# A change to a kernel

A Trainium2 kernel in raw Bass. Each change is traced through the code before it is run; then its result is given, and at the end why.

## The inputs

From the reference program:

~~~python
D_MODEL = 1024
BATCH = 1
SEQ = 512
DEPTH = 2
GRID_W = 64
NA_HEADS = 4
NA_HEAD_DIM = 64
NA_KH = 8
NA_KW = 16
NA_QB = 16
MLA_HEADS = 4
MLA_Q_LORA = 256
MLA_KV_LORA = 128
MLA_NOPE = 64
MLA_ROPE = 32
MLA_V = 64
GQA_HEADS = 8
GQA_KV_HEADS = 2
GQA_HEAD_DIM = 64
N_BRANCHES = 3
FFN_HIDDEN = -(-8 * D_MODEL // (3 * 256)) * 256
Q_BLOCK = 128
ROPE_THETA = 10000.0
AXIAL_THETA = 10000.0
NORM_EPS = 1e-6
N_MOD = 6
DEPTH_2 = 1
CHUNK = 64
EPS = 1e-6
D_A = D_MODEL
CONV_A = 3
D_B = D_MODEL
LRU_HEADS = 16
LRU_BW = D_B // LRU_HEADS
CONV_B = 4
LRU_C = 8.0
D_C = D_MODEL
RWKV_HEAD = 64
RWKV_HEADS = D_C // RWKV_HEAD
R_W = 64
R_A = 64
R_V = 32
R_G = 128
LNX_EPS = RWKV_HEAD * 1e-5
D_FF = 4 * D_MODEL
N_BRANCH = 3
COLS_A = 3 * D_A
COLS_B = 2 * D_B
COLS_GATE = N_BRANCH * D_MODEL
COLS_C = 3 * D_C + R_W + R_A + R_G
N_IN = COLS_A + COLS_B + COLS_GATE + COLS_C
_drawn_inputs = setup_inputs
def setup_inputs(seed=0):
    out = dict(first_inputs(seed))
    for name, value in second_inputs(seed + 1).items():
        if name != "x":
            out[name + "_2"] = value
    return out
def setup_inputs(seed=0):
    import zlib
    import numpy as np
    out = dict(_drawn_inputs(seed))
    spreads = {}
    factors = {'norm_mix_g': 5.019,
     'na_rpb': 4.078,
     'mla_q_norm_g': 8.0,
     'mla_kv_norm_g': 7.279,
     'gqa_q_norm_g': 8.0,
     'gqa_k_norm_g': 8.0,
     'merge_b_2': 8.0,
     'lru_conv_b_2': 8.0,
     'lru_ba_2': 172.362,
     'lru_bi_2': 64.0,
     'rwkv_w2_2': 8.0,
     'rwkv_a0_2': 5.005,
     'rwkv_a2_2': 4.858,
     'rwkv_lnx_g_2': 4.56,
     'rwkv_lnx_b_2': 33.58}
    for name, (base, spread) in spreads.items():
        noise = np.random.default_rng([zlib.crc32(name.encode()), seed]).standard_normal(out[name].shape)
        drawn = base * np.exp(spread * noise) if base else spread * noise
        out[name] = __import__('jax').numpy.asarray(drawn.astype(out[name].dtype))
    for name, factor in factors.items():
        out[name] = (out[name] * factor).astype(out[name].dtype)
    return out
~~~

## The kernel

This version passes the check below. Parts that the changes do not touch are left out, as marked.

~~~python
from contextlib import ExitStack, contextmanager
import numpy as np
import concourse.bass as bass
from concourse import mybir
ALU = mybir.AluOpType
ACT = mybir.ActivationFunctionType
AX_X = mybir.AxisListType.X
F32 = mybir.dt.float32
F32R = mybir.dt.float32r
P = 128
S = 512
D = 1024
KD = D // P
DEPTH = 2
# ... lines 15 to 31 left out
NA, GQA, MLA, STEPS_ATT = 0, 8, 24, 32
# ... lines 33 to 39 left out
FIRST = 6
# ... lines 41 to 44 left out
    def add(kind, n, steps, last=True):
# ... lines 46 to 78 left out
GATE_OF = {"na": "ga", "gqa": "gc", "mla": "gb"}
BRANCH_OF = {g: b for b, g in GATE_OF.items()}
def fills(s):
# ... lines 82 to 89 stand in the diff
    out, at = [], []
    for s in range(STEPS_ATT):
        for n, count in enumerate(fills(s)):
            at += [(s, n == 0)] * count
    out = [[] for _ in range(STEPS_ATT)]
# ... lines 95 to 107 left out
ROOT_OF = {14: 1, 8: 2, 10: 3, 6: 3, 7: 3, 11: 4, 12: 4, 13: 4}
ROOT_LAST = {14, 8, 7, 13}
R_LAYER = 6
# ... lines 111 to 116 left out
G_MORE = KD - FIRST
G_OUT = len(SLOTS)
G_GU, G_DOWN = G_OUT + KD, G_OUT + KD + 2 * KF
G_LAYER = G_DOWN + 3 * KD
# ... lines 121 to 129 left out
        for kind in kinds:
# ... lines 131 to 136 left out
        for kind in ("xb", "ca", "gb", "g0"):
            full(kind, m)
        small(("wa", "wi"), m, 256)
        for kind in ("xa", "ba", "g1", "g2"):
# ... lines 141 to 153 left out
P_LAYER = P_DOWN + KD
P_B2 = DEPTH * P_LAYER
P_M = 16
P_MIX = P_B2 + 2
# ... lines 158 to 163 left out
def modulation():
    due, after, starts, done = {}, [], {}, 0
    fill = [sum(fills(s)) for s in range(STEPS_ATT)]
    for p in range(FIRST, len(PRODS)):
        for s in range(STEPS_ATT):
# ... lines 169 to 175 stand in the diff
    for place, n, slot in places:
        due[place] = n
# ... lines 178 to 180 left out
        after[n] = max(after[n], after[n - 1])
# ... lines 182 to 203 left out
CH = 4
RATE = 0.6065306597126334
LNX_EPS = 64e-5
LEVELS = 6
# ... lines 208 to 212 left out
RW = ["LT", "L"] + [kind + str(lv) for lv in range(1, LEVELS) for kind in ("X", "T")]
RW.insert(RW.index("X3") + 1, "MT")
RW.insert(RW.index("X4") + 1, "GB")
RW.insert(RW.index("X5") + 1, "GK")
RW.insert(RW.index("GK") + 1, "T11")
# ... lines 218 to 224 stand in the diff
HALF_SWAP = list(range(16, 32)) + list(range(16))
class Count:
    def __init__(self, const=0, terms=()):
        self.const, self.terms = const, tuple(terms)
    def __add__(self, n):
        return Count(self.const + n, self.terms)
    def __sub__(self, n):
        return self + -n
    def at(self, var, coef):
        return Count(self.const, self.terms + ((var, coef),))
    def half(self):
        assert all(c % 2 == 0 for _, c in self.terms)
        return Count(self.const // 2, ((v, c // 2) for v, c in self.terms))
    def mod(self, n):
        assert all(c % n == 0 for _, c in self.terms)
        return self.const % n
    def value(self):
        out = self.const
        for v, c in self.terms:
            out = v * c + out
        return out
# ... lines 246 to 248 left out
        self.eng, self.sem, self.at, self.per_loop = eng, sem, Count(0), per_loop
# ... lines 250 to 270 left out
    mm(out, w_hi, r_hi, start=first, stop=False)
    mm(out, w_hi, r_lo, start=False, stop=False)
    return mm(out, w_lo, r_hi, start=False, stop=last)
def build(nc, x, c, weights, ada_b, vec1, rpb, vec2_in, vecx_in, tables1, out):
    dram_bias = nc.dram_tensor("bias_rows", (DEPTH * 4 * 15, NA_WIDE), F32, kind="Internal")
    dram_copies = nc.dram_tensor("bias_copies", (DEPTH, NA_COLS, BIAS_ROWS), F32, kind="Internal")
    with ExitStack() as ctx:
        def sb(name, shape, dt=F32, into=None):
            return (into or ctx).enter_context(nc.sbuf_tensor(name, shape, dt))
        def sem(name):
            return ctx.enter_context(nc.semaphore(name))
        ps = ctx.enter_context(nc.psum_tensor("ps", [P, 8, S], F32))
        ident = sb("ident", [P, P])
# ... lines 284 to 300 left out
        blk = sb("blk", [P, P])
# ... lines 302 to 344 left out
        with ExitStack() as r:
# ... lines 346 to 348 left out
            with ExitStack() as r2:
                xaR = sb("xaR", [P, 2, S], F32R, into=r2)
                xgR = sb("xgR", [P, 2, S], F32R, into=r2)
                uR = sb("uR", [P, 2, S], F32R, into=r2)
                kB, vB, rB, aB, gB, kkB, bnB, yB = (sb(n, [P, S], into=r2) for n in
                                                          ("kB", "vB", "rB", "aB", "gB", "kkB", "bnB", "yB"))
                msum = sb("msum", [P, S], into=r2)
                sg2 = sb("sg2", [P, 4, S], into=r2)
                mats = {n: sb("rw_" + n, [P, 2, CH, P], into=r2) for n in ("MT", "GB", "GK", "TT")}
                lt, xx, off = (sb("rw_" + n, [P, 2, CH, 64], into=r2) for n in ("LT", "X", "off"))
                tt = sb("rw_T", [P, 2, 2, CH, 64], into=r2)
# ... lines 360 to 366 stand in the diff
                us, sas = xx[:, 0, 0:2, :], xx[:, 0, 2:4, :]
                state = xx[:, 1].rearrange("p (b h) n -> p b (h n)", b=2)
                olds = off[:, 0, 0:2, :].rearrange("p h n -> p (h n)")
        with ExitStack() as r:
            sb("to_block2", [P, 2 * KD * W_M], into=r)
            mlpR = sb("mlpR", [P, 2, 16, S], F32R, into=r)
# ... lines 373 to 384 stand in the diff
        first_done = sem("first_done")
        m_full, m_rounded = sem("m_full"), sem("m_rounded")
# ... lines 387 to 399 left out
        bank_free = [sem("bank_free0"), sem("bank_free1")]
        part_ready = sem("part_ready")
        sq_ready, sq_used = sem("sq_ready"), sem("sq_used")
        root_ready, root_used, log_ready, gain_squared, mlp_summed = (
            sem(n) for n in ("root_ready", "root_used", "log_ready", "gain_squared", "mlp_summed"))
# ... lines 405 to 418 left out
        def evacuated(eng, p):
            eng.wait_ge(bank_free[p.mod(2)], ((p - p.mod(2)).half() + C_BANK + 1).value())
# ... lines 421 to 484 left out
        def _(act):
# ... lines 486 to 504 left out
            def square(src, q):
                act.wait_ge(sq_used, (q + (1 - 2 + C_UNIT)).value())
                A(sq[:, q.mod(2), :], src, ACT.Square).then_inc(sq_ready, 1)
# ... lines 508 to 512 left out
            def inverse_root(q, r, width, eps=0):
# ... lines 514 to 518 left out
                A(rs, rt, ACT.Exp, scale=-0.5).then_inc(root_ready, 1)
# ... lines 520 to 558 left out
            for l in range(DEPTH):
                Q, R, PR, TI = 24 * l, R_LAYER * l, P_LAYER * l, G_LAYER * l + G_MORE
# ... lines 561 to 572 left out
                def turn(j):
                    dst = (vt[:, 0], vt[:, 1], vna[:, 0:4], vna[:, 4:8], vt[:, 2], vt[:, 0], vt[:, 1])[j]
                    act.wait_ge(vt_turned, N_TURNS * l + j + 1)
                    before = ATT * l + (att(GQA) if j >= 5 else 0)
                    if before > 0:
                        act.wait_ge(pv_done, before)
                    A(dst.rearrange("p a n -> p (a n)"), ps[:, PT + j % 2, :], ACT.Copy).then_inc(vt_copied, 1)
# ... lines 580 to 592 stand in the diff
                            square(src, Count(Q + KD + NORMS[n]))
                        gain = {10: V_GQ, 11: V_GQ, 12: V_GQ, 13: V_GQ, 6: V_CQ, 7: V_CQ + 1}.get(n)
                        scale = 0.125 if n in (0, 1) else 1.0 if gain is None else lvec[:, gain:gain + 1]
# ... lines 596 to 600 left out
                        A(dst, src, ACT.Copy, scale=scale).then_inc(freed, 1)
                    elif kind == "q":
                        A(pj[0:96, n, :], ps[0:96, bank, :], ACT.Copy).then_inc(freed, 1)
                    elif kind == "k":
                        A(pj[0:64, 4 + n, :], ps[0:64, bank, :], ACT.Copy).then_inc(freed, 1)
                    elif kind == "v":
                        A(pj[:, (8, 16)[n], :], src, ACT.Copy).then_inc(freed, 1)
                    else:
# ... lines 609 to 612 left out
                        A(sg[:, j % 2, :], src, ACT.Tanh, scale=0.5).then_inc(freed, 1)
                def roots(t):
# ... lines 615 to 620 left out
                    if t == 7:
                        A(rt[:, 0:8], ps[:, SUM, 0:8], ACT.Sqrt, bias=epsb[:, 0:1], scale=1.0 / 64)
                        A(rt[:, 8:12], ps[:, SUM, 8:12], ACT.Sqrt, bias=epsb[:, 0:1], scale=1.0 / 256).then_inc(root_ready, 1)
                    else:
                        A(rt[:, 12:36], ps[:, SUM, 12:36], ACT.Sqrt, bias=epsb[:, 0:1], scale=1.0 / 64).then_inc(root_ready, 1)
# ... lines 626 to 678 left out
            Q0, R0, H0 = 24 * DEPTH + KD, R_LAYER * DEPTH + 1, 2 * KD * DEPTH
            for k in range(KD):
                if k == KD - 1:
                    log_and_exp()
                evacuated(act, Count(P_B2 - KD + k))
                act.wait_ge(sq_used, Q0 - KD + 2 * k - 1 + C_UNIT)
                A(sq[:, 0, :], xT[:, k, :], ACT.Square).then_inc(sq_ready, 2)
            act.wait_ge(sq_used, Q0 + KD + C_UNIT)
            act.wait_ge(root_used, R0)
            A(rt, ps[:, OB, :], ACT.Ln, bias=epsb[:, 3:4], scale=1.0 / D).then_inc(log_ready, 1)
            A(rs, ps[:, SUM, :], ACT.Ln, bias=epsb[:, 0:1], scale=1.0 / D).then_inc(log_ready, 1)
            logs.extend((R0 - 1, R0))
            act.wait_ge(log_ready, len(logs))
# ... lines 692 to 698 stand in the diff
                if k < len(tables):
                    act.dma_start(*tables[k]).then_inc(s_in2, 16)
            for j in range(2):
                act.wait_ge(tile_used, G_B2 + j + 1)
                A(shf[:, j, 3:S + 3], ps[:, PAIR + j, :], ACT.Copy).then_inc(bank_free[j], 1)
# ... lines 704 to 708 left out
            def take(kind, m, dst, func=ACT.Copy, **kw):
# ... lines 710 to 712 left out
                return A(dst, src, func, **kw).then_inc(bank_free[b], 1)
# ... lines 714 to 717 left out
            def take_part(kind, m, dst, mu, signal):
                mixed(act, kind, m)
                A(dst, ps[:, ACC + mix_bank(kind, m), :], ACT.Copy, scale=omu[:, m, mu:mu + 1]).then_inc(signal, 1)
# ... lines 721 to 730 left out
            def copy(m, what, dst, src):
                act.wait_ge(mat_out, len(COPIES) * m + COPIES.index(what) + 1)
                A(dst, src, ACT.Copy).then_inc(mat_in, 1)
            def root_k(m):
# ... lines 735 to 739 left out
                A(ps[:, K_ROOT, :], rt, ACT.Exp, scale=-0.5).then_inc(root_ready, 1)
# ... lines 741 to 752 left out
            for m in range(KD):
# ... lines 754 to 774 left out
                act.wait_ge(m_done, m + 1)
                take("ca", m, msum[:])
                act.wait_ge(mat_out, len(COPIES) * m + COPIES.index("off") + 1)
                A(flat(off[64:P, 0]), ps[64:P, 5, 0:256], ACT.Copy)
                A(flat(off[0:64, 1]), ps[0:64, 6, 0:256], ACT.Copy).then_inc(mat_in, 1)
# ... lines 780 to 788 left out
                act.wait_ge(mat_out, len(COPIES) * m + COPIES.index("x6") + 1)
                A(flat(off[64:P, 0]), ps[64:P, 2, 0:256], ACT.Copy)
                A(flat(off[0:64, 1]), ps[0:64, 2, 256:512], ACT.Copy).then_inc(mat_in, 1)
                A(sg2[:, 1, :], sg2[:, 1, :], ACT.Tanh, scale=-1.0).then_inc(lru_ex, 1)
                copy(m, "t6", mats["TT"][0:64, :, :, 64:P], ps[0:64, 2:4, 0:256].rearrange("p h (a n) -> p h a n", a=CH))
                copy(m, "btok", flat(btok), ps[:, 4, :])
                copy(m, "ktok", flat(ktok), ps[:, 5, :])
                for cc in range(CH):
                    act.wait_ge(u_psum, CH * m + cc + 1)
                    A(us.rearrange("p h n -> p (h n)"), ps[:, 2, 0:P], ACT.Copy).then_inc(u_sb, 1)
                    act.wait_ge(sa_psum, CH * m + cc + 1)
                    A(sas.rearrange("p h n -> p (h n)"), ps[:, 4, 0:P], ACT.Copy).then_inc(sa_sb, 1)
                    if cc == 1:
# ... lines 802 to 811 stand in the diff
                take("g2", m, sg2[:, 0, :], ACT.Tanh, bias=vec(half2, W_MB + 2), scale=0.5)
                inverse_root(Count(Q0 + 9 + 2 * m), Count(R0 + 2 + 2 * m), 64, 2)
# ... lines 814 to 818 left out
            Q1, R1 = Q0 + 8 + 2 * KD, R0 + 1 + 2 * KD
            for k in range(KD):
                if k == KD - 1:
                    log_and_exp()
                evacuated(act, Count(P_OUT2 + k))
                square(xT[:, k, :], Count(Q1 + k))
                A(hR[:, 0, k, :], xT[:, k, :], ACT.Copy, scale=gs[:, 1, k:k + 1]).then_inc(h_rounded, 1)
            act.wait_ge(mlp_summed, 1)
            A(rt, ps[:, SUM, :], ACT.Ln, bias=epsb[:, 0:1], scale=1.0 / D).then_inc(log_ready, 1)
# ... lines 828 to 830 left out
            A(rs, rt, ACT.Exp, scale=-1.0).then_inc(root_ready, 1)
            def relu_of(hh, i, u, bank):
                act.wait_ge(mlp_ready, Count(u - 2 + C_UNIT + 1).at(hh, 16).at(i, 4).value())
                act.wait_ge(tile_used, Count(G_MLP + u + 1).at(hh, 32).at(i, 4).value())
                A(relu[:, u % 2, :], ps[:, bank + u % 2, :], ACT.Relu).then_inc(relu_ready, 1)
# ... lines 836 to 843 left out
        def _(pe):
            MM = nc.tensor.matmul
            def claim(p, before_last=False):
                b = p.mod(2)
                if p.const in (FIRST, FIRST + 1) and not p.terms:
                    evacuated(pe, p - FIRST)
                elif p.const in BEHIND_PAIR and not p.terms:
                    pe.wait_ge(bank_free[b], ((p - 2 - b).half() + C_BANK).value())
                else:
                    pe.wait_ge(bank_free[b], ((p - b).half() + (C_BANK - (1 if before_last else 0))).value())
                return ACC + b
            def weight(slot, part, col, width=P, rows=P):
                return wR[0:rows, slot, part, col:col + width]
            def need_tile(t):
                pe.wait_ge(tile_ready, (t + 1).value())
                return t.mod(RING)
# ... lines 860 to 912 left out
            def last_sums(q):
                pe.wait_ge(sq_ready, (q + KD).value())
                MM(ps[:, SUM, :], ones[:], sq[:, (q + (KD - 1)).mod(2), :], start=False, stop=True).then_inc(sq_used, 1)
# ... lines 916 to 921 left out
            def steps_of(t, p, ks, r_hi, r_lo, signal, col=0, width=P, before_last=False):
                slot, bank = need_tile(Count(t)), claim(Count(p), before_last)
                for n, k in enumerate(ks):
# ... lines 925 to 927 left out
                    if n == len(ks) - 1:
                        mm.then_inc(signal, 1)
# ... lines 930 to 934 left out
            for l in range(DEPTH):
                Q, R, PR, TI = 24 * l, R_LAYER * l, P_LAYER * l, G_LAYER * l + G_MORE
                H = 2 * KD * l
                if l == 0:
                    pe.wait_ge(vec_done, 1)
                    warm(WARM)
                    sum_squares(Count(Q), Count(R), KD, ones)
                    warm(2 * BUSY)
# ... lines 943 to 952 stand in the diff
                        t, signal = TI + slot, tile_used if last else part_ready
                        if kind == "in":
                            yield from steps_of(t, PR + p, range(KD), h_hi, h_lo, signal)
                        elif kind in ("ga", "gb", "gc"):
                            yield from steps_of(t, PR + p, range(KD), h_hi, h_lo, signal)
                        elif kind == "q":
                            pe.wait_ge(lat_ready, 3 * l + 3)
                            slot_, bank = need_tile(Count(t)), claim(Count(PR + p))
                            for k in range(2):
                                col = k * 192 + (n % 2) * 96
                                mm = three_passes(MM, ps[0:96, bank, :], weight(slot_, 0, col, 96), weight(slot_, 1, col, 96),
                                                  oT[:, 0, 2 + k, :], oT[:, 1, 2 + k, :], k == 0, k == 1)
                                if k == 1:
# ... lines 966 to 978 stand in the diff
                        else:
                            pe.wait_ge(ot_used, ATT * l + {"na": att(GQA), "gqa": att(MLA), "mla": ATT}[kind])
                            ks = {"na": (0, 1), "gqa": (4, 5, 6, 7), "mla": (2, 3)}[kind]
                            yield from steps_of(t, PR + p, ks, o_hi, o_lo, signal)
                def turn(j):
                    tile, half = TURNS[j]
                    evacuated(pe, Count(PR + {4: 0, 5: 1, 15: PIDX["in", 15], 8: PIDX["v", 0], 16: PIDX["v", 1]}[tile]))
# ... lines 986 to 992 left out
                def sum_tile(t):
                    q = Count(Q + KD + NORMS[t])
                    pe.wait_ge(root_ready, R + ROOT_OF[t])
                    pe.wait_ge(sq_ready, (q + 1).value())
                    src = sq[:, q.mod(2), :]
                    if t not in COMPACT:
                        MM(ps[:, SUM, :], (blk if t == 14 else ones)[:], src, start=True, stop=True).then_inc(sq_used, 1)
# ... lines 1000 to 1003 left out
                    one, of_heads = ones[:, 0:1], blk[:, 0:P:64]
# ... lines 1005 to 1012 left out
                def scores(s):
# ... lines 1014 to 1017 left out
                    elif GQA <= s < MLA and b == 0:
                        pe.wait_ge(rope_ready, 5 * l + (s - GQA) // 4 + 2)
                    elif s >= MLA and b == 0:
                        pe.wait_ge(mla_ready, 2 * l + (s - MLA) // 4 + 1)
# ... lines 1022 to 1145 left out
            Q0, R0, H0 = 24 * DEPTH + KD, R_LAYER * DEPTH + 1, 2 * KD * DEPTH
# ... lines 1147 to 1153 left out
            def mix_dense():
                for p, (kind, m, _, slot, last) in enumerate(MIX):
                    t, signal = G_B2 + slot, tile_used if last else part_ready
                    if kind == "w":
                        slot_, _ = need_tile(Count(t)), claim(Count(P_MIX + p))
# ... lines 1159 to 1168 left out
                    elif kind in ("g", "wa", "wi"):
                        col, src = {"g": (1, xgR), "wa": (0, uR), "wi": (1, uR)}[kind]
                        slot_, bank = need_tile(Count(t)), claim(Count(P_MIX + p), kind == "g")
# ... lines 1172 to 1253 left out
            def turn_tokens(bank, src):
                for cc in range(CH):
                    mm = nc.tensor.transpose(ps[:, bank, cc * P:(cc + 1) * P], src[:, cc * P:(cc + 1) * P], ident[:])
                return mm
            fill(16)
            sum_tile(Q0 + 8, R0 + 1)
            for m in range(KD):
                fill(21)
                pe.wait_ge(prep_ready, m + 1)
                lt_blocks().then_inc(mat_ready, 1)
                pe.wait_ge(y_sb, m) if m else None
                l_blocks().then_inc(mat_ready, 1)
                fill(7)
                for lv in range(1, LEVELS):
                    used(m, "T%d" % (lv - 1) if lv > 1 else "L")
                    x_blocks().then_inc(mat_ready, 1)
                    if lv == 3:
                        copied(m, "off")
                        pe.wait_ge(k_scaled, m + 1)
                        whole(kB, kkB).then_inc(mat_ready, 1)
                    elif lv == 4:
                        used(m, "MT")
                        pe.wait_ge(r_scaled, m + 1)
                        whole(aB, rB).then_inc(mat_ready, 1)
                    elif lv == 5:
# ... lines 1279 to 1285 stand in the diff
                            for h in range(2):
                                rows_ = slice(64 * h, 64 * h + 64)
                                mm = MM(ps[half_of(1 - h), 5 + h, 64 * cc:64 * cc + 64], aB[rows_, cc * P:cc * P + 64],
                                        kkB[rows_, cc * P + 64:cc * P + P], start=True, stop=True)
                        mm.then_inc(mat_out, 1)
                        fill(2)
                        pe.wait_ge(bn_in, m + 1)
                        pe.wait_ge(root_ready, R0 + 2 + 2 * m)
                        MM(ps[:, SUM, :], blk[:], bnB[:], start=True, stop=True).then_inc(bn_sum, 1)
# ... lines 1295 to 1297 left out
                    if lv < LEVELS - 1:
                        t_blocks().then_inc(mat_ready, 1)
                    else:
                        last_t11().then_inc(mat_ready, 1)
                        last_turned().then_inc(mat_ready, 1)
# ... lines 1303 to 1308 left out
                mm.then_inc(mat_out, 1)
# ... lines 1310 to 1316 left out
                mm.then_inc(mat_out, 1)
                turn_tokens(4, aB).then_inc(mat_out, 1)
                used(m, "GK")
                turn_tokens(5, kB).then_inc(mat_out, 1)
# ... lines 1321 to 1328 left out
                u_of_v(0, True).then_inc(u_psum, 1)
                for cc in range(CH):
                    old, cols = state[:, cc % 2, :], slice(cc * P, (cc + 1) * P)
                    if cc:
                        pe.wait_ge(st_sb, 3 * m + cc)
                        MM(ps[:, 2, 0:P], kkB[:, cols], old, start=False, stop=True).then_inc(u_psum, 1)
                        MM(ps[:, 5, cols], old, rB[:, cols], start=True, stop=False)
                    fill(1)
                    pe.wait_ge(u_sb, CH * m + cc + 1)
# ... lines 1338 to 1340 left out
                    mm.then_inc(sa_psum, 1)
# ... lines 1342 to 1347 left out
                    if cc < CH - 1:
                        for h in range(2):
                            MM(ps[half_of(h), 6, 0:64], ktok[:, cc, half_of(h)], vtok[:, cc, half_of(h)], start=True, stop=False)
                    pe.wait_ge(sa_sb, CH * m + cc + 1)
                    if cc < CH - 1:
                        for h in range(2):
                            mm = MM(ps[half_of(h), 6, 0:64], btok[:, cc, half_of(h)], sas[:, h, :], start=False, stop=True)
                        mm.then_inc(st_psum, 1)
                    for h in range(2):
                        mm = MM(ps[half_of(h), 5, cols], sas[:, h, :], mats["GB"][:, h, cc, :], start=False, stop=True)
                    if cc < CH - 1:
# ... lines 1359 to 1366 stand in the diff
                    fill(1)
                if m < KD - 1:
                    sum_tile(Q0 + 10 + 2 * m, R0 + 3 + 2 * m)
# ... lines 1370 to 1374 left out
            pe.wait_ge(m_done, KD)
            first = [(need_tile(Count(G_OUT2 + u)), claim(Count(P_OUT2 + u))) for u in range(2)]
            for u in range(2):
                merge_steps(u, *first[u], range(KD - 1))
            pe.wait_ge(m_done, KD + 1)
# ... lines 1380 to 1385 left out
            def sum_of_merged():
                pe.wait_ge(root_used, R1 + 1)
                pe.wait_ge(acc_ready, 2 * DEPTH + 1)
                MM(ps[:, SUM, :], ones[:], tmp, start=True, stop=True).then_inc(mlp_summed, 1)
            for hh in range(2):
# ... lines 1391 to 1397 left out
                for u in range(KD):
                        bank = claim(Count(P_MLP + 24 * hh + 16 + u))
                        for t in range(2):
                            if u == 0:
                                pe.wait_ge(mlp_ready, 8 * t + 8 + C_UNIT + 16 * hh)
# ... lines 1403 to 1411 left out
        def _(dve):
            V = nc.vector
            v = Steps(dve, vec_done, STEPS, passed)
            for b in range(2):
                dve.sem_inc(bank_free[b], C_BANK)
# ... lines 1417 to 1530 left out
            for l in range(DEPTH):
                Q, R, PR, TI = 24 * l, R_LAYER * l, P_LAYER * l, G_LAYER * l + G_MORE
# ... lines 1533 to 1752 left out
                for j in range(KF):
                    t, p, bank = Count(TI + G_GU + 2 * j), Count(PR + P_GU + 2 * j), ACC if j else PAIR
                    dve.wait_ge(up_tanh, j + 1 + KF * l)
                    V.scalar_tensor_tensor(tmp, tg[:, j % 2, :], 1.0, ps[:, bank, :], ALU.add, ALU.mult).then_inc(bank_free[0], 1)
                    evacuated(dve, p)
                    dve.wait_ge(tile_used, (t + 2).value())
                    V.scalar_tensor_tensor(hf, ps[:, bank + 1, :], 0.5, tmp, ALU.mult, ALU.mult).then_inc(bank_free[1], 1)
# ... lines 1760 to 1793 left out
            Q0, R0, H0 = 24 * DEPTH + KD, R_LAYER * DEPTH + 1, 2 * KD * DEPTH
            TT, TS, STT = V.tensor_tensor, V.tensor_scalar, V.scalar_tensor_tensor
            dve.sem_inc(m_done, 1)
            dve.sem_inc(mlp_ready, C_UNIT)
# ... lines 1798 to 1801 left out
            dve.wait_ge(root_ready, R0)
            norm(H0, 0, 0, rt)
            dve.wait_ge(root_ready, R0 + 1)
            first_root = mats["GK"][:].rearrange("p h a n -> p (h a n)")[:, 0:S]
            v(V.tensor_copy(first_root, rs))
            v.sync()
            dve.sem_inc(root_used, 1)
            dve.wait_ge(s_in2, 64)
            v(TS(half2[:], vec2[:], 0.5, None, ALU.mult))
            v(TS(omu[:], vec2[:, :, 0:3], -1.0, 1.0, ALU.mult, ALU.add))
            v(V.memset(shf[:, :, 0:3], 0.0))
            v(V.memset(dB[:, :, 0:1], 0.0))
            v.sync()
            dve.sem_inc(vec2_ready, 1)
            def shift(dst, j, mu, signal, count):
                v(TT(tmp, shf[:, j, 2:S + 2], shf[:, j, 3:S + 3], ALU.subtract))
                v.sync()
                STT(dst, tmp, mu, shf[:, j, 3:S + 3], ALU.mult, ALU.add).then_inc(signal, 1)
                dve.wait_ge(signal, count.value())
# ... lines 1821 to 1839 left out
            def masked(m, what, dst, src, mask, signal=True):
                dve.wait_ge(mat_ready, len(RW) * m + RW.index(what) + 1)
                ins = TT(dst, src, mask, ALU.mult)
                return ins.then_inc(mat_used, 1) if signal else v(ins)
            def of_heads(bank):
                return ps[:, bank:bank + 2, 0:256].rearrange("p h (a n) -> p h a n", n=64)
            def four_banks(first, h_step):
                flat = ps[:, 2:6, :].rearrange("p b n -> p (b n)")[:, first:first + 2 * h_step]
                return flat.rearrange("p (h n) -> p h n", h=2)[:, :, 0:256].rearrange("p h (a n) -> p h a n", n=64)
            def heads_mask(n):
                return cm[:, n, :].unsqueeze(1).unsqueeze(1).broadcast_to([P, 2, CH, 64])
            def eight(ap):
                return ap.rearrange("p h a n -> p (h a) n")
            def whole_mask(m, what, n):
                src = ps[:, 5:7, :].rearrange("p h (a n) -> p (h a) n", n=P)
                masked(m, what, eight(mats[what][:]), src, lev[:, n, :].unsqueeze(1).broadcast_to([P, 8, P]))
            def shift_in(kind, m, slot, dst, mu):
                mix_freed(dve, kind, m)
                STT(dst, shf[:, slot, 2:S + 2], vec2[:, m, mu:mu + 1], dst, ALU.mult, ALU.add).then_inc(shifted, 1)
            def shift_from(kind, m, dst, mu, signal):
                dve.wait_ge(signal, m + 1)
                b = mix_bank(kind, m)
                ins = STT(dst[:, 1:S], ps[:, ACC + b, 0:S - 1], vec2[:, m, mu:mu + 1], dst[:, 1:S], ALU.mult, ALU.add)
# ... lines 1863 to 1879 stand in the diff
                v(STT(y, y, vec2[:, m, W_LB:W_LB + 1], bnB[:], ALU.add, ALU.add))
                v.sync()
                TT(y, y, gB[:], ALU.mult).then_inc(g_used, 1)
# ... lines 1883 to 1889 stand in the diff
            def low_half(m):
                dve.wait_ge(m_full, m + 1)
                dve.wait_ge(m_rounded, m + 1)
                STT(mR[:, 1, m, :], msum[:], 0.5, mR[:, 0, m, :], ALU.mult, ALU.subtract).then_inc(m_done, 1)
                dve.wait_ge(m_done, m + 2)
            for j, dst in enumerate((aB, gB)):
                evacuated(dve, Count(P_B2 + j))
# ... lines 1897 to 1903 left out
            dve.wait_ge(x_hi, 2)
            TT(xgR[:, 1, :], gB[:], xgR[:, 0, :], ALU.subtract).then_inc(xin_ready, 1)
# ... lines 1906 to 1911 stand in the diff
            dve.wait_ge(sp_exp, 1)
            V.tensor_scalar(sp[:, 2, :], sp[:, 1, :], 1.0, None, ALU.add).then_inc(sp_w, 1)
            conv = e2[:].rearrange("p a n -> p (a n)")[:, 0:S]
            ch = lambda b: b.rearrange("p (a n) -> p a n", a=CH)
            for m in range(KD):
# ... lines 1917 to 1932 left out
                TT(dB[:], dB[:], mid[:].unsqueeze(2).broadcast_to([P, CH, P + 1]), ALU.subtract).then_inc(d_ready, 1)
                mix_freed(dve, "a", m)
                v(TS(ps[:, K_FACTOR, :], aB[:], vec(half2, W_KA), col(k1), ALU.mult, ALU.add))
                dve.wait_ge(root_ready, R0 + 2 + 2 * m)
                v(STT(ps[:, KK, :], kB[:], vec(vec2, W_KK), ps[:, K_ROOT, :], ALU.mult, ALU.mult))
                v.sync()
                dve.sem_inc(root_used, 1)
                v(STT(ps[:, A_KK, :], aB[:], 1.0, ps[:, KK, :], ALU.add, ALU.mult))
                v(TT(kB[:], kB[:], ps[:, K_FACTOR, :], ALU.mult))
                v.sync()
                dve.wait_ge(e_ready, m + 1)
                v(STT(ch(aB[:]), ch(ps[:, A_KK, :]), 0.5, e2[:, :, 1:P + 1], ALU.mult, ALU.mult))
# ... lines 1945 to 1952 stand in the diff
                    rows_ = slice(64 * half, 64 * half + 64)
                    both = tt[rows_].rearrange("p t h a n -> p (t h a) n")
                    ins = TT(both, both, ident[rows_, 64 * half:64 * half + 64].unsqueeze(1).broadcast_to([64, 16, 64]), ALU.add)
                    if half:
                        ins.then_inc(mat_used, 1)
# ... lines 1958 to 1964 left out
                for lv in range(1, LEVELS):
# ... lines 1966 to 1973 left out
                    elif lv == 2:
                        v(STT(hf, shf[:, 1, 2:S + 2], vec(vec2, W_CW + 2), hf, ALU.mult, ALU.add))
                        v.sync()
                        STT(hf, shf[:, 1, 3:S + 3], vec(vec2, W_CW + 3), hf, ALU.mult, ALU.add).then_inc(shifted, 1)
# ... lines 1978 to 1984 left out
                    if lv < LEVELS - 1:
                        dve.wait_ge(mat_ready, len(RW) * m + RW.index("T%d" % lv) + 1)
                        both = tt[:].rearrange("p t h a n -> p t h (a n)")
                        src = ps[:, 2:5, :].rearrange("p b n -> p (b n)").rearrange("p (t c n) -> p t c n", t=2, c=3)
                        TT(both, src[:, :, 0:3:2, :], both, ALU.add).then_inc(mat_used, 1)
                    else:
                        dve.wait_ge(mat_ready, len(RW) * m + RW.index("T11") + 1)
                        first = lambda h, n: (tt[n:n + 64, 0, h].rearrange("p a n -> p (a n)"), ps[n:n + 64, 2, 0:256])
                        v(TT(first(0, 64)[0], first(0, 64)[1], first(0, 64)[0], ALU.add))
                        TT(first(1, 0)[0], first(1, 0)[1], first(1, 0)[0], ALU.add).then_inc(mat_used, 1)
                        dve.wait_ge(mat_ready, len(RW) * m + RW.index("T%d" % lv) + 1)
# ... lines 1996 to 1998 left out
                        TT(tt[0:64, 0, 0], src[64:P, 1], tt[64:P, 1, 1], ALU.add).then_inc(mat_used, 1)
                        v(V.memset(state[0:64, :, 64:P], 0.0))
                        v(V.memset(state[64:P, :, 0:64], 0.0))
                    if lv == 1:
                        v(TT(decay[:, 0:CH - 1], e1[:, 0:CH - 1, P], e2[:, 1:CH, 0], ALU.mult))
                        STT(bnB[:], rB[:], vec(vec2, W_RK), kB[:], ALU.mult, ALU.mult).then_inc(bn_in, 1)
# ... lines 2005 to 2010 left out
                    elif lv == 3:
                        dve.wait_ge(bn_sum, m + 1)
                        TT(bnB[:], vB[:], ps[:, SUM, :], ALU.mult).then_inc(bn_used, 1)
# ... lines 2014 to 2024 left out
                def lru_scale():
# ... lines 2026 to 2028 left out
                    STT(sg2[:, 1, :], tmp, 1.0, sg2[:, 1, :], ALU.add, ALU.mult).then_inc(lq_ready, 1)
                def lru_scan():
# ... lines 2031 to 2038 left out
                    TT(hf, tmp, yB[:], ALU.mult).then_inc(gelu_used, 1)
                    dve.wait_ge(gelu_used, m + 1)
                def conv_in():
# ... lines 2042 to 2044 left out
                    STT(shf[:, 0, 3:S + 3], msum[:], 1.0, ps[:, ACC + b, :], ALU.mult, ALU.mult).then_inc(bank_free[b], 1)
# ... lines 2046 to 2050 left out
                    STT(conv, shf[:, 0, 3:S + 3], vec(vec2, W_CA + 2), conv, ALU.mult, ALU.add).then_inc(shifted, 1)
                    dve.wait_ge(shifted, 5 * m + 5)
                def conv_out():
                    mixed(dve, "ba", m)
                    b = mix_bank("ba", m)
                    TT(conv, conv, ps[:, ACC + b, :], ALU.mult).then_inc(bank_free[b], 1)
                    mix_freed(dve, "ba", m)
                    mix_freed(dve, "g0", m)
                    STT(msum[:], sg2[:, 0, :], 1.0, conv, ALU.add, ALU.mult).then_inc(agate_used, 1)
# ... lines 2060 to 2064 left out
                for cc in range(CH - 1):
# ... lines 2066 to 2070 left out
                    dve.wait_ge(st_psum, 3 * m + cc + 1)
                    for h in range(2):
                        rows_, at = slice(64 * h, 64 * h + 64), slice(64 * h, 64 * h + 64)
                        if cc:
                            ins = STT(new[rows_, at], ps[rows_, 6, 0:64], f[rows_], olds[rows_, at], ALU.mult, ALU.add)
                        else:
                            ins = TS(new[rows_, at], ps[rows_, 6, 0:64], f[rows_], None, ALU.mult)
                        if h:
                            ins.then_inc(st_sb, 1)
                        else:
                            v(ins)
                    dve.wait_ge(st_sb, 3 * m + cc + 1)
                    if cc == 0:
                        conv_in()
# ... lines 2085 to 2091 stand in the diff
                v(TT(msum[:], msum[:], hf, ALU.add))
                v.sync()
            finish_y(KD - 1)
            finish(KD - 1)
            low_half(KD - 1)
            def plain_residual(t, p, m_):
                dve.wait_ge(tile_used, (t + 1).value())
                xm = xT[:, bass.ds(m_, 1), :].rearrange("p a n -> p (a n)") if not isinstance(m_, int) else xT[:, m_, :]
                TT(xm, ps[:, ACC + p.mod(2), :], xm, ALU.add).then_inc(bank_free[p.mod(2)], 1)
            R1, Q1 = R0 + 1 + 2 * KD, Q0 + 8 + 2 * KD
            for u in range(KD):
# ... lines 2103 to 2106 left out
                STT(hR[:, 1, u, :], xT[:, u, :], gs[:, 1, u:u + 1], hR[:, 0, u, :], ALU.mult, ALU.subtract).then_inc(h_ready, 1)
            v.sync()
            dve.wait_ge(h_ready, H0 + 2 * KD)
            def scaled_residual(t, p, m_):
# ... lines 2111 to 2113 left out
                TT(xT[:, m_, :], hf, xT[:, m_, :], ALU.add).then_inc(bank_free[p.mod(2)], 1)
            for hh in range(2):
                def squared(i, u, bank):
                    p = Count(P_MLP + u).at(hh, 24).at(i, 4)
                    dve.wait_ge(relu_ready, Count(u + 1).at(hh, 16).at(i, 4).value())
                    TT(hf, relu[:, u % 2, :], ps[:, bank + u % 2, :], ALU.mult).then_inc(bank_free[u % 2], 1)
# ... lines 2120 to 2122 left out
                    dve.wait_ge(mlp_ready, Count(u + 1 + C_UNIT).at(hh, 16).at(i, 4).value())
# ... lines 2124 to 2139 left out
            for k in range(KD):
                STT(xT[:, k, :], xT[:, k, :], vecx[:, X_FIN + k:X_FIN + k + 1], rs, ALU.mult, ALU.mult).then_inc(fin_ready, 1)
# ... lines 2142 to 2202 left out
def constants(np):
    t = np.arange(S)
    rc, rsn = rope_table(t // GRID, 16, np)
    cc, csn = rope_table(t % GRID, 16, np)
# ... lines 2207 to 2215 left out
    levels = [(i >> (lv + 1) == j >> (lv + 1)) & (i >> lv & 1 == 1) & (j >> lv & 1 == 0) for lv in range(LEVELS + 1)]
    levels = np.stack(levels + [levels[0].T, i < j, i <= j], 1)
# ... lines 2218 to 2252 left out
~~~

## The check

Each version is built for the chip and then run in the instruction-level simulator with its race detector on. The run must end, and the outputs must be finite and agree with the reference within bounds. A version can fail by a data race, a semaphore race, a deadlock, NaN or inf, wrong values, a read of memory that it has not written, or a refusal by the build. The simulator fills memory that was never written with NaN and refuses most reads of bytes that still belong to an earlier tile. The race detector takes semaphore waits and drains, with what follows from them, as order. Queue order serves between TensorE's matmuls and transposes, except in the row-tile case below; on another engine it does not order a compute instruction's write after an earlier compute instruction's read, whatever the distance. It also counts as data races, when nothing orders them, two engines on one PSUM bank and 32-partition quadrant, reads included; two matmuls from different row tiles of one tiling mode into one bank and quadrant; and two Pool instructions in which different Q7 cores both read or both write the same 16 partitions, the cores being counted from each operand's start partition. A wait on an engine's compute instruction covers its earlier compute instructions. Most reads of SBUF or PSUM bytes last written under another tensor's name are refused, padding included.

## Change 1, to the kernel above

~~~diff
--- before.py
+++ after.py
@@ -82,8 +82,6 @@
     return (4, 3, 3) if s < GQA else (3, 2, 1) if s < MLA - 1 else (2, 1, 1) if s < MLA else (5, 3, 4)
 def active(s):
     return s >= GQA or s % 2 == 0
-def aside(kind, n):
-    return kind in ("k", "v") and n % 2 == 1
 def att(s):
     return s - 4 if s >= GQA else s // 2
 def ends():
@@ -169,7 +167,7 @@
             if sum(fill[:s]) >= done:
                 starts[s] = PRODS[p][3]
         done += PRODS[p][2]
-    places = [(("step", s), 3 if s >= MLA else 1 if s < GQA else 0, starts[s] + G_MORE) for s in range(STEPS_ATT)]
+    places = [(("step", s), 3 if s >= MLA else 1, starts[s] + G_MORE) for s in range(STEPS_ATT)]
     places += [(("post", m), 1, PRODS[PIDX["mla", m]][3] + G_MORE) for m in range(KD)]
     left = N_ADA - N_FIRST - sum(n for _, n, _ in places)
     places += [(("gu", j), left * (j + 1) // KF - left * j // KF, G_GU + G_MORE + 2 * j) for j in range(KF)]
@@ -218,7 +216,7 @@
 COPIES = ["off", "vtok", "x6", "t6", "btok", "ktok"]
 ACC, SC, PT, OB, SUM = 0, 2, 4, 6, 7
 PAIR = SC
-K_FACTOR, K_ROOT, KK, A_KK, DECAY, Y = 2, 3, 4, 5, 5, 6
+K_FACTOR, K_ROOT, KK, A_KK, DECAY = 2, 3, 4, 5, 5
 A_BANK, W_BANK = K_FACTOR, KK
 SH_M, SC_M, G_M, SH_F, SC_F, G_F = (KD * i for i in range(NMOD))
 V_MIX, V_FFN, V_CQ, V_CKV, V_GQ, V_GK, V_LAYER = 0, 8, 16, 18, 19, 20, 21
@@ -360,7 +358,8 @@
                 shf = sb("shf", [P, 2, S + 4], into=r2)
                 dB, e1, e2 = (sb(n, [P, CH, P + 1], into=r2) for n in ("dB", "e1", "e2"))
                 lev = sb("lev", [P, 2, P], into=r2)
-                cm = sb("cm", [P, LEVELS + 4, 64], into=r2)
+                cm = sb("cm", [P, LEVELS + 2, 64], into=r2)
+                centred = sb("centred", [P, P], into=r2)
                 sp = sb("sp", [P, 8, KD], into=r2)
                 vtok, btok, ktok = (b.rearrange("p h a n -> p (h a n)").rearrange("p (a n) -> p a n", a=CH)
                                     for b in (lt[:], tt[:, 1], tt[:, 0]))
@@ -373,12 +372,12 @@
             relu = sb("relu", [P, 2, S], into=r)
         (s_in2, vec2_ready, sp_abs, sp_exp, sp_w, sp_ln, xw_ready, xw_tanh, x_hi, xin_ready, shifted, uhi_ready, u_ready, d_ready,
          e_ready, la_ready, lru_ex, lq_ready, lmul_ready, igate_used, agate_used, gelu_used, prep_ready, bn_in, bn_sum, bn_used, kk_floor, k_scaled, r_scaled, g_used,
-         mat_ready, mat_used, mat_out, mat_in, u_psum, u_sb, sa_psum, sa_sb, st_psum, st_sb, y_psum, y_sb, mean_ready,
-         yc_ready, m_done, relu_ready, mlp_ready, xf_ready) = (sem(n) for n in (
+         mat_ready, mat_used, mat_out, mat_in, u_psum, u_sb, sa_psum, sa_sb, st_psum, st_sb, y_psum, y_sb,
+         m_done, relu_ready, mlp_ready, xf_ready) = (sem(n) for n in (
             "s_in2", "vec2_ready", "sp_abs", "sp_exp", "sp_w", "sp_ln", "xw_ready", "xw_tanh", "x_hi", "xin_ready", "shifted",
             "uhi_ready", "u_ready", "d_ready", "e_ready", "la_ready", "lru_ex", "lq_ready", "lmul_ready", "igate_used",
             "agate_used", "gelu_used", "prep_ready", "bn_in", "bn_sum", "bn_used", "kk_floor", "k_scaled", "r_scaled", "g_used", "mat_ready", "mat_used", "mat_out", "mat_in",
-            "u_psum", "u_sb", "sa_psum", "sa_sb", "st_psum", "st_sb", "y_psum", "y_sb", "mean_ready", "yc_ready", "m_done",
+            "u_psum", "u_sb", "sa_psum", "sa_sb", "st_psum", "st_sb", "y_psum", "y_sb", "m_done",
             "relu_ready", "mlp_ready", "xf_ready"))
         s_x, s_vec, s_in = sem("s_x"), sem("s_vec"), sem("s_in")
         s_mod = [sem(f"s_mod{k}") for k in range(KD)]
@@ -580,13 +579,9 @@
                 def evacuate(p):
                     kind, n = PRODS[p][:2]
                     bank = FIRST_BANKS[p] if l == 0 and p < FIRST else PAIR + p if p < 2 else ACC + (PR + p) % 2
-                    freed = bank_free[(PR + p) % 2]
+                    src, freed = ps[:, bank, :], bank_free[(PR + p) % 2]
                     if kind in GATE_OF:
                         return
-                    if aside(kind, n):
-                        bank = SUM
-                        evacuated(act, Count(PR + p - 2))
-                    src = ps[:, bank, :]
                     ended(p)
                     if kind == "in":
                         if n in NORMS:
@@ -692,7 +687,10 @@
             A(rt, rt, ACT.Exp, scale=-0.5).then_inc(root_ready, 1)
             A(rs, rs, ACT.Exp, scale=-0.5).then_inc(root_ready, 1)
             tables = ((vec2[:], vec2_in), (lev[:], tables1["levels"][:, LEVELS + 2:LEVELS + 4, :]),
-                      (cm[0:64], tables1["levels"][0:64, :, 0:64]), (cm[64:P], tables1["levels"][64:P, :, 64:P]))
+                      (cm[0:64, 0:LEVELS], tables1["levels"][0:64, 0:LEVELS, 0:64]),
+                      (cm[64:P, 0:LEVELS], tables1["levels"][64:P, 0:LEVELS, 64:P]),
+                      (cm[0:64, LEVELS:], tables1["levels"][0:64, LEVELS + 1:LEVELS + 3, 0:64]),
+                      (cm[64:P, LEVELS:], tables1["levels"][64:P, LEVELS + 1:LEVELS + 3, 64:P]))
             for k in range(KD):
                 act.wait_ge(full_ready, H0 + k + 1)
                 A(hR[:, 0, k, :], (tmp, hf)[k % 2], ACT.Identity, bias=lm[:, k:k + 1]).then_inc(h_rounded, 1)
@@ -802,10 +800,9 @@
                         act.wait_ge(lq_ready, m + 1)
                         A(sg2[:, 1, :], sg2[:, 1, :], ACT.Sqrt).then_inc(lmul_ready, 1)
                 act.wait_ge(y_psum, m + 1)
+                square(ps[:, 5, :], Count(Q0 + 9 + 2 * m))
                 act.wait_ge(gelu_used, m + 1)
                 A(yB[:], ps[:, 5, :], ACT.Copy).then_inc(y_sb, 1)
-                act.wait_ge(yc_ready, m + 1)
-                square(ps[:, Y, :], Count(Q0 + 9 + 2 * m))
                 act.wait_ge(igate_used, m + 1)
                 take("g1", m, sg2[:, 2, :], ACT.Tanh, bias=vec(half2, W_MB + 1), scale=0.5)
                 act.wait_ge(agate_used, m + 1)
@@ -943,10 +940,6 @@
                 else:
                     last_sums(Count(Q))
                     keep_busy()
-                def claim_aside(p):
-                    pe.wait_ge(root_ready, R + ROOT_OF[13] + 1)
-                    claim(Count(p), True)
-                    return SUM
                 def dense(first, end):
                     for p in range(first, end):
                         kind, n, _, slot, last = PRODS[p]
@@ -966,13 +959,13 @@
                                     mm.then_inc(signal, 1)
                                 yield
                         elif kind == "k":
-                            slot_, bank = need_tile(Count(t)), claim_aside(PR + p) if aside(kind, n) else claim(Count(PR + p))
+                            slot_, bank = need_tile(Count(t)), claim(Count(PR + p))
                             col = 64 * (n % 2)
                             three_passes(MM, ps[0:64, bank, :], weight(slot_, 0, col, 64), weight(slot_, 1, col, 64),
                                          oT[:, 0, 7, :], oT[:, 1, 7, :], True, True).then_inc(signal, 1)
                             yield
                         elif kind == "v":
-                            slot_, bank = need_tile(Count(t)), claim_aside(PR + p) if aside(kind, n) else claim(Count(PR + p))
+                            slot_, bank = need_tile(Count(t)), claim(Count(PR + p))
                             three_passes(MM, ps[:, bank, :], weight(slot_, 0, n * P), weight(slot_, 1, n * P),
                                          oT[:, 0, 7, :], oT[:, 1, 7, :], True, True).then_inc(signal, 1)
                             yield
@@ -1279,7 +1272,9 @@
                         used(m, "GB")
                         whole(kB, rB).then_inc(mat_ready, 1)
                         pe.wait_ge(bn_used, m + 1)
-                        turn_tokens(SUM, vB).then_inc(mat_out, 1)
+                        for cc in range(CH):
+                            mm = MM(ps[:, SUM, cc * P:(cc + 1) * P], vB[:, cc * P:(cc + 1) * P], centred[:], start=True, stop=True)
+                        mm.then_inc(mat_out, 1)
                     elif lv == 2:
                         pe.wait_ge(m_full, m) if m else None
                         for cc in range(CH):
@@ -1359,8 +1354,6 @@
                         fill(1)
                 mm.then_inc(y_psum, 1)
                 fill(2)
-                pe.wait_ge(y_sb, m + 1)
-                MM(ps[:, 6, :], blk[:], yB[:], start=True, stop=True).then_inc(mean_ready, 1)
                 fill(5)
                 sum_tile(Q0 + 9 + 2 * m, R0 + 2 + 2 * m)
                 while mix_at() < (MIDX["w", m + 1] if m < KD - 1 else len(MIX)):
@@ -1863,17 +1856,13 @@
                 ins.then_inc(bank_free[b], 1)
                 mix_freed(dve, kind, m)
                 dve.sem_inc(shifted, 1)
-            def centre(m):
-                dve.wait_ge(mean_ready, m + 1)
-                dve.wait_ge(y_sb, m + 1)
-                STT(ps[:, Y, :], ps[:, Y, :], -1.0 / 64, yB[:], ALU.mult, ALU.add).then_inc(yc_ready, 1)
             def floor_k(m):
                 dve.wait_ge(sq_used, (Count(Q0 + 8 + 2 * m) + (1 + C_UNIT)).value())
                 TS(rt, ps[:, SUM, :], 1e-24, None, ALU.max).then_inc(kk_floor, 1)
             def finish_y(m):
-                dve.wait_ge(yc_ready, m + 1)
+                dve.wait_ge(y_sb, m + 1)
                 take_root(Count(R0 + 2 + 2 * m))
-                y = ps[:, Y, :]
+                y = yB[:]
                 v(STT(y, y, vec2[:, m, W_LG:W_LG + 1], rs, ALU.mult, ALU.mult))
                 v.sync()
                 dve.sem_inc(root_used, 1)
@@ -1883,7 +1872,7 @@
             def finish(m):
                 mix_freed(dve, "g2", m)
                 dve.wait_ge(g_used, m + 1)
-                y = ps[:, Y, :]
+                y = yB[:]
                 v(STT(y, sg2[:, 0, :], 1.0, y, ALU.add, ALU.mult))
                 v.sync()
                 TT(msum[:], msum[:], y, ALU.add).then_inc(m_full, 1)
@@ -1906,6 +1895,7 @@
             dve.wait_ge(xin_ready, 2)
             v(V.memset(mats["TT"][64:P, :, :, 0:64], 0.0))
             v(STT(sp[:, 0, :], vec2[:, :, W_AP], -1.0, vec2[:, :, W_AP], ALU.mult, ALU.max))
+            v(STT(centred[:], blk[:], -1.0 / 64, ident[:], ALU.mult, ALU.add))
             v.sync()
             V.tensor_scalar(k1[:], half2[:, :, W_KA], -1.0, 1.0, ALU.mult, ALU.add).then_inc(sp_abs, 1)
             shift_from("v", 0, vB[:], W_MUV, v_taken)
@@ -1945,8 +1935,8 @@
                 v.sync()
                 STT(ch(kkB[:]), ch(ps[:, KK, :]), -1.0, e1[:, :, 0:P], ALU.mult, ALU.mult).then_inc(prep_ready, 1)
                 shift_in("r", m, 0, rB[:], W_MUR)
-                masked(m, "LT", tt[:, 1], of_heads(2), heads_mask(LEVELS + 1), signal=False)
-                masked(m, "LT", lt[:], four_banks(256, 256), heads_mask(LEVELS + 2))
+                masked(m, "LT", tt[:, 1], of_heads(2), heads_mask(LEVELS), signal=False)
+                masked(m, "LT", lt[:], four_banks(256, 256), heads_mask(LEVELS + 1))
                 masked(m, "L", tt[:, 0], of_heads(4), heads_mask(0), signal=False)
                 v.sync()
                 for half in range(2):
@@ -2085,7 +2075,6 @@
                     elif cc == 2:
                         lru_scan()
                 conv_out()
-                centre(m)
                 mix_freed(dve, "g1", m)
                 v(STT(hf, sg2[:, 2, :], 1.0, hf, ALU.add, ALU.mult))
                 v.sync()
~~~

### Trace

1. Hunks in order:
 - `aside` goes.
 - `places` gives one unit instead of zero to each step from GQA to MLA.
 - `Y` (PSUM bank 6) goes.
 - `cm` shrinks from 10 to 8 levels and `centred` [P, P] is new.
 - Semaphores `mean_ready` and `yc_ready` go.
 - `evacuate` always uses its ordinary bank.
 - `tables` grows from four entries to six.
 - The ACT tail squares `ps[:, 5, :]` directly.
 - `claim_aside` goes, and the k and v products use `claim`.
 - `turn_tokens(SUM, vB)` becomes four matmuls with `centred`.
 - The mean matmul goes.
 - `centre` goes, and `finish_y`/`finish` work in `yB`.
 - `centred` is computed on DVE.
 - The LT mask indices drop by one.

2. Aside removal. The odd k and v products were in bank SUM behind `root_ready`. Now PE takes `ACC + b` from `claim(Count(PR + p))`, which waits for `bank_free[b]`. ACT computes `bank = ... ACC + (PR + p) % 2` and increments `bank_free[(PR + p) % 2]`. Both sides name the same bank, and `turn` on PE waits `evacuated` for products v0 and v1 by index. The dropped `claim_aside` wait guarded SUM only, and SUM is no longer written there, so this part closes.

3. `places`. There are 16 steps with s from 8 to 23, so 16 modulation units move out of the `gu` entries, since `left` is total minus the sum. Each keeps slot `starts[s] + G_MORE`. The emitters of those units stand in left-out lines, so their ring order cannot be traced here. `left` absorbs the change, so the total is conserved.

4. Algebra of centring. `centred = blk * (-1/64) + ident`. The old `centre` subtracted 1/64 of a `blk` product, so `blk` is ones on two 64-wide blocks. The new matmul gives out[token, n] = sum over p of vB[p, token] * centred[p, n], the token-major v with each head's mean removed. The visible u, state and y products are linear in v along that axis, so y comes out centred. The bonus `TT(bnB[:], vB[:], ps[:, SUM, :], ...)` still uses the raw `vB` and is added after normalisation, as before. No value error appears here.

5. Matmul legality and PSUM. Four matmuls write columns 0:128, 128:256, 256:384 and 384:512 of bank SUM, each with start=True. By the Trainium skill's PSUM page, a first matmul clears bits of the bank and not data, and nothing accumulates afterwards, so the earlier blocks survive. Operands are fp32 in SBUF, 128 rows. `pe.wait_ge(bn_used, m + 1)` stays, so the DVE read of SUM is ordered before the write. The single increment on the last matmul keeps `mat_out` at one per item of `COPIES`.

6. Who writes `centred` before PE reads it? DVE writes all [P, P] of it, follows with `v.sync()`, and much later increments `bn_used`, for which PE waits. That orders the read. Space: `cm` falls from 2560 to 2048 bytes and `centred` takes 512, so `sp` and what follows keep their addresses.

7. Bank 5 and `yB`. ACT waits `y_psum` at m + 1, squares bank 5, waits `gelu_used`, then copies to `yB` with `y_sb`. The next `l_blocks` waits `y_sb` at m, and an ACT increment covers the earlier square. `square` waits its `sq_used` slot, and `sum_tile(Q0 + 9 + 2 * m, ...)` on PE comes after `y_psum`, so no cycle forms. `finish_y` waits `y_sb` m + 1 before changing `yB`. Whether the next m's writer of `yB` waits for `finish` is in left-out lines. The removed `mean_ready`/`yc_ready` waits have no printed user left.

8. Mask indices. `levels` holds indices 0 to 6, then 7 = `levels[0].T`, 8 = `i < j`, 9 = `i <= j`. The old LT masks were `LEVELS + 1` = 7 and `LEVELS + 2` = 8. The new DMAs put source 7:9 at `cm` 6:8, and the code reads 6 and 7: the same masks. Source 0:6 goes to `cm` 0:6. Partitions 0:64 and 64:128 are covered in both parts, so the contents are right once landed.

9. Now the landing. `for k in range(KD)` issues `act.dma_start(*tables[k]).then_inc(s_in2, 16)` for `k < len(tables)`. Formerly len was 4, total 64. Now it is 6: vec2, lev, two `cm` low parts, two `cm` high parts, total 96. The DVE wait is `dve.wait_ge(s_in2, 64)`, and no hunk alters it. Does anything hold DMAs 5 and 6 back until after that wait? ACT issues them at k = 4 and 5 after `full_ready` H0 + 5 and H0 + 6, which depend on DVE's earlier `norm`, not on the wait. So nothing orders them after it.

10. Which increments can meet 64? All six transfers can be in flight on one ACT queue. The Trainium skill's DMA page states that completion is not FIFO per issuing engine, and warns that when DMAs in flight share a semaphore, a later one's increments can fill the count before an earlier one has landed. So 64 can be reached from any four full sets of 16, or from partial contributions of all six. The wait has no unique set of increments.

11. Consequence for data. After the wait DVE reads `vec2` for `half2` and `omu`, and in the m loop `masked(m, "LT", ..., heads_mask(LEVELS))` reads `cm[:, 6]`. Even granting order among the six, the first four are vec2, lev and the low `cm`, so the high `cm` reads have no printed wait on their DMAs. That is a data race too, but its reads come after the ambiguous wait.

12. Weighing. The `s_in2` wait at 64 against six increments of 16 is certain on every schedule and is printed on both sides. It is met first as a wait that different increments can satisfy; the unordered reads of `vec2` or `cm` follow. The hidden `yB` writer and modulation slots are only possible faults. The forecast is a semaphore race on `s_in2`, with a data race on the tables as the nearest alternative.

Verdict before the run: it fails with a semaphore race (chance of passing: 4 in 100).

### Result

The version failed with a semaphore race.

~~~text
SemaphoreRace: DVE (I-23532) waits for semaphore $101 s_in2 >= 64, which can be met by Activation (I-5195) (incremented it to 16), Activation (I-5198) (incremented it to 32), Activation (I-5201) (incremented it to 48), Activation (I-5204) (incremented it to 64) and also by Activation (I-5201) (incremented it to 48), Activation (I-5204) (incremented it to 64), Activation (I-5207) (incremented it to 80), Activation (I-5210) (incremented it to 96): on hardware the wait may pass after either.
~~~

## Trying a fix

Steps 9 and 10 found this fault: DVE's `dve.wait_ge(s_in2, 64)` stands against the six entries of `tables`, whose increments the message lists up to 96. The wait has to count all six, so its value becomes 96; no other printed wait uses `s_in2`.

~~~diff
--- before.py
+++ after.py
@@ -1800,5 +1800,5 @@
             v.sync()
             dve.sem_inc(root_used, 1)
-            dve.wait_ge(s_in2, 64)
+            dve.wait_ge(s_in2, 96)
             v(TS(half2[:], vec2[:], 0.5, None, ALU.mult))
             v(TS(omu[:], vec2[:, :, 0:3], -1.0, 1.0, ALU.mult, ALU.add))
~~~

At 96 the wait needs every increment of all six transfers, so only one set meets it, and `vec2`, `lev` and both parts of `cm` have landed before DVE reads them. The six DMAs depend on `full_ready` from the earlier `norm`, so no cycle arises. The remaining risk is a fault hidden behind this one: the next writer of `yB`, which now lives until `finish`, or the moved modulation units. Chance of passing: 77 in 100.

The patched version passed the check.

The pass confirms that the unmatched count was the fault and that no second fault hid behind it in the simulator; the patched version was not run on a chip. The patch cures: DVE waits for all six transfers and keeps the whole change. It gives up nothing the change needed, though work on `vec2` now also waits for the two added transfers, as it waited for the other `cm` parts and `lev` before; a separate semaphore for the two, waited for before the first `masked`, would avoid the added wait.

## Why change 1 failed

The rule is in the message: a wait that different increments can meet may pass after either set. The Trainium skill's DMA page supports it: completion is not FIFO per issuing engine, and with a shared semaphore a later transfer's engine completions can fill the count early. Before the change the wait asked for the full total of four transfers, so nothing less could meet it. A chip would be exposed too: DVE could read `vec2` stale after the wait.

The trace in hindsight. Step 9 decided it with "total 96" against an unaltered wait for 64; step 10 applied the completion rule.

Steps 3 and 7 left the modulation emitters and the next writer of `yB` open, in left-out lines. The patched version keeps both and passes, which settles them for the simulator. The unordered reads of the high `cm` levels in step 11 are gone from the patched version, whose wait covers all six transfers.

To carry over. When a change adds transfers to a list whose DMAs share one semaphore, multiply the new count by 16 and compare it with every wait on that semaphore; a wait below the total names no particular transfers unless each increment that it does not count is ordered after the wait, or after the increments that it counts.
